# A change to a kernel

A Trainium2 kernel in raw Bass. Each change is traced through the code before it is run; then its result is given, and at the end why.

## The inputs

From the reference program:

~~~python
D_MODEL = 1024
BATCH = 1
SEQ = 256
DEPTH = 1
MEM_LEN = 256
NORM_EPS = 1e-6
SSD_HEAD_DIM = 64
SSD_HEADS = D_MODEL // SSD_HEAD_DIM
SSD_INNER = SSD_HEADS * SSD_HEAD_DIM
SSD_GROUPS = 4
SSD_HEADS_PER_GROUP = SSD_HEADS // SSD_GROUPS
SSD_STATE = 128
SSD_CONV = 4
SSD_CHUNK = 128
SSD_CONV_CH = SSD_INNER + 2 * SSD_GROUPS * SSD_STATE
FOX_HEAD_DIM = 128
FOX_HEADS = D_MODEL // FOX_HEAD_DIM
FOX_INNER = FOX_HEADS * FOX_HEAD_DIM
Q_BLOCK = 128
N_BRANCH = 2
IN_SPLITS = (SSD_INNER, SSD_CONV_CH, SSD_HEADS, FOX_INNER, FOX_INNER, FOX_INNER, FOX_HEADS, N_BRANCH * D_MODEL)
IN_COLS = sum(IN_SPLITS)
X_HEADS = 4
X_HEAD_DIM = D_MODEL // X_HEADS
N_EXPERTS = 32
TOP_K = 4
D_EXPERT = D_MODEL
SWIGLU_ALPHA = 1.702
SWIGLU_LIMIT = 7.0
EXPERT_BLOCK = 128
kernel_name = 'hybrid_ssd_fox_moe_layer'
~~~

The reference program's inputs, by name, type and shape:

~~~text
x: float32 [1, 256, 1024]
mem: float32 [1, 256, 1024]
norm_mix_g: float32 [1, 1024]
w_in: float32 [1, 1024, 8216]
conv_w: float32 [1, 4, 2048]
conv_b: float32 [1, 2048]
dt_bias: float32 [1, 16]
a_log: float32 [1, 16]
d_skip: float32 [1, 16]
ssd_norm_g: float32 [1, 1024]
w_ssd_branch: float32 [1, 1024, 1024]
b_forget: float32 [1, 8]
w_fox_branch: float32 [1, 1024, 1024]
b_gates: float32 [1, 2, 1024]
w_out: float32 [1, 1024, 1024]
norm_cross_g: float32 [1, 1024]
norm_mem_g: float32 [1, 1024]
w_cross_q: float32 [1, 1024, 1024]
w_cross_kv: float32 [1, 1024, 2048]
w_cross_o: float32 [1, 1024, 1024]
norm_ffn_g: float32 [1, 1024]
w_router: float32 [1, 1024, 32]
b_router: float32 [1, 32]
w_expert_in: float32 [1, 32, 1024, 2048]
b_expert_in: float32 [1, 32, 2048]
w_expert_out: float32 [1, 32, 1024, 1024]
b_expert_out: float32 [1, 32, 1024]
norm_final_g: float32 [1024]
~~~

## The kernel

This version passes the check below. Parts that the changes do not touch are left out, as marked.

~~~python
from contextlib import ExitStack
import numpy as np
import concourse.bass as bass
from concourse import mybir
D = 1024
S = 256
P = 128
KT = D // P
TB = S // P
SSD_H, SSD_P = 16, 64
SSD_G = 4
FOX_H = 8
X_H, X_D = 4, 256
NE, TOPK = 32, 4
DE = 1024
SLOTS = 64
MAX_EXTRA = S // SLOTS - 1
MAX_ITEMS = NE + TOPK * S // SLOTS
# ... lines 19 to 25 stand in the diff
NO_SLOT = 4096.0
MASKED = -1e30
NO_LOGIT = -3e38
TABLES_AT = 2
SPARED, AHEAD = 3, 14
FOX_SCALE = 128 ** -0.5
X_SCALE = X_D ** -0.5
C_Z, C_XBC, C_DT, C_Q, C_K, C_V, C_F, C_G = 0, 1024, 3072, 3088, 4112, 5136, 6160, 6168
def layer_program(nc, x, mem, norm_mix_g, w_in, conv_w, conv_b, dt_bias, a_log, d_skip, ssd_norm_g,
# ... lines 35 to 42 left out
    def add(name, w, col0, *numbers):
# ... lines 44 to 46 left out
    add("xbc", win, C_XBC, *range(8))
    add("z", win, C_Z, *range(4))
    add("q", win, C_Q, *range(4))
    add("k", win, C_K, *range(4))
    add("v", win, C_V, *range(4))
    add("gate", win, C_G, *range(8))
    add("ssd", w_ssd[0], 0, *range(4))
    add("fox", w_fox[0], 0, *range(4))
    add("ck", w_ckv[0], 0, 0)
    add("out", w_out[0], 0, *range(4))
    add("ck", w_ckv[0], 0, 1, 2, 3)
    add("cq", w_cq[0], 0, *range(4))
    add("cv", w_ckv[0], D, *range(4))
    add("co", w_co[0], 0, *range(4))
# ... lines 61 to 63 left out
    def unit(name, n):
        return next(u for u, (a, b, _) in enumerate(units) if (a, b) == (name, n))
# ... lines 66 to 74 left out
    with ExitStack() as ctx:
        def sb(name, shape, dt=f32):
            return ctx.enter_context(nc.sbuf_tensor(name, shape, dt))
        def sem(name):
            return ctx.enter_context(nc.semaphore(name))
        PAGE = 2048
        arena = sb("arena", [P, 25 * PAGE])
        arena_at = nc.sbuf_base - 4 * 25 * PAGE
        def page(n, count=PAGE, at=0):
            return arena[:, n * PAGE + at:n * PAGE + at + count]
        def tiles(ap, n):
            return ap.rearrange("p (c t) -> p c t", c=n)
        def rounded(name, first, shape):
            return nc.alloc_sbuf_tensor_at(name, shape, f32r, offset=arena_at + 4 * PAGE * first)
        xin = tiles(page(0), TB)
        memin = tiles(page(1), TB)
        xb = tiles(page(2, 16 * 260), 16)
        cbm = tiles(page(4, 1536, 64), SSD_G)
        PT = page(4, 384, 64)
        xc = tiles(page(5, 2 * PAGE), 16)
        zs = tiles(page(8), KT)
        xdt = tiles(page(9), TB)
        qT, kT, V = tiles(page(0), KT), tiles(page(1), KT), tiles(page(7), TB)
        dm = [page(2, 384, 384 * j) for j in range(4)]
        ytmp = [page(3, 256, 256 * j) for j in range(2)]
        gate = tiles(page(2, 2 * PAGE), 16)
        merged = tiles(page(5), KT)
        mtmp = tiles(page(0), KT)
        ft = [page(4, 384, 448 + 384 * j) for j in range(2)]
        negc = page(4, 384, 1216)
        kxT, Vx, qx = tiles(page(6), KT), tiles(page(7), TB), tiles(page(20), KT)
        xp = [page(21, 512, 512 * j) for j in range(2)]
        xPT = page(21, 512, 1024)
        w_raw = nc.alloc_sbuf_tensor_at("w_raw", [P, 2, KT, 256], f32, offset=arena_at + 4 * PAGE * 14)
# ... lines 109 to 112 left out
        for name, first in (("A", 16), ("B", 18), ("C", 8)):
            splits[name] = [rounded(f"{name}_{part}", first + j, [P, KT, S]) for j, part in enumerate(("hi", "lo"))]
# ... lines 115 to 122 left out
        xgs, xgT, glu = (w_at(512 * j, 512) for j in range(3))
# ... lines 124 to 126 left out
        outsb = tiles(page(1), TB)
# ... lines 128 to 141 left out
        W_AT = (0, 2, 4, 6, 8, 10, 14, 16, 18, 20, 23)
# ... lines 143 to 175 left out
        def table(n, rows=P):
            at = [next(table_at) for _ in range(n)][0]
# ... lines 178 to 180 left out
        lg, em, msk = (by_block(table(1)) for _ in range(3))
# ... lines 182 to 194 left out
        further = slice(NE, NI)
        sel = wrt[:, 0:4, :].rearrange("p k n -> p (k n)")
        i8 = sb("i8", [P, TB, 8], u32)
        smal = sb("smal", [P, TB, 4])
        ec = sb("ec", [NE, 8])
        meta = sb("meta", [1, NI + 1], i32)
        ps = ctx.enter_context(nc.psum_tensor("ps", [P, 8, 512], f32))
# ... lines 202 to 210 left out
        pool_chain, dve_chain, act_chain = sem("pool_chain"), sem("dve_chain"), sem("act_chain")
# ... lines 212 to 234 left out
        gate_sig = sem("gate_sig")
        x_psum, x_max, x_exp, x_norm = sem("x_psum"), sem("x_max"), sem("x_exp"), sem("x_norm")
        xpt_psum, xpt_copied, xo_psum, ox_hi, ox_lo = (sem("xpt_psum"), sem("xpt_copied"),
                                                       sem("xo_psum"), sem("ox_hi"), sem("ox_lo"))
        tok_psum, tok_ready = sem("tok_psum"), sem("tok_ready")
# ... lines 240 to 255 stand in the diff
        h_psum, glu_ready, sig_ready, act_ready = (sem("h_psum"), sem("glu_ready"),
                                                   sem("sig_ready"), sem("act_ready"))
        xg_psum, xg_copied, xgt_psum, xgt_ready = (sem("xg_psum"), sem("xg_copied"),
                                                   sem("xgt_psum"), sem("xgt_ready"))
        sgt_psum, sgt_ready, at_psum, at_ready = (sem("sgt_psum"), sem("sgt_ready"),
# ... lines 261 to 268 stand in the diff
                return n // CHUNKS, n % CHUNKS
            return ((NE - 2, 0), (NE - 2, 1), (NE - 1, 0), (NE - 1, 1), (NE - 2, 2), (NE - 1, 2))[n - last]
        def e_source(n, h):
            i, s = e_at(n)
            if s < 2:
                return w_ein[0, i, 512 * s:512 * (s + 1), :].rearrange("(p h c) n -> p h (c n)", h=2, c=2)[:, h, :]
# ... lines 275 to 278 left out
        def e_half(n, h):
            return page(W_AT[e_slot(n, h)], 2 * PAGE)
        def e_free(n, h):
            i, s = e_at(n)
            if s == 0:
                return e_used, 4 * i + h + 1
            if h:
# ... lines 286 to 292 stand in the diff
                b_ = e_slot(n_, h_) - (0 if by_half(n_) else h_)
                if n_ < PIECES and (h_ == 0 or by_half(n_)):
                    filled[b_] += 32 if 2 * n_ + h_ <= 12 and 2 * n_ + h_ != SPARED else 16
                loads[n_, h_] = (e_loaded[b_], filled[b_])
        def whole(engine, expert, s, quad):
            to = page(W_AT[2 * quad], 4 * PAGE)
# ... lines 299 to 302 left out
            engine.dma_start(to, source).then_inc(e_loaded[2 * quad], 16)
        block = ctx.enter_context(nc.Block())
        @block.sync
        def _(sp_):
            for half in range(2):
                cols = slice(512 * half, 512 * (half + 1))
                sp_.dma_start(xin[:, :, cols], x[0][:, cols].rearrange("(b p) d -> p b d", p=P)).then_inc(ld_xs[half], 16)
# ... lines 310 to 313 left out
            def piece(m, k):
                n, h, cols = m // 2, m % 2, slice(PAGE * k, PAGE * (k + 1))
                sp_.dma_start(e_half(n, h)[:, cols], e_source(n, h)[:, cols]).then_inc(e_loaded[e_slot(n, h)], 16)
# ... lines 317 to 359 left out
            sp_.dma_start(e_half(*ahead_of)[:, PAGE:2 * PAGE], e_source(*ahead_of)[:, PAGE:2 * PAGE]).then_inc(ahead_loaded, 16)
# ... lines 361 to 367 left out
            sp_.dma_start(spare, e_source(SPARED // 2, SPARED % 2)[:, PAGE:2 * PAGE]).then_inc(spare_loaded, 16)
# ... lines 369 to 375 left out
            for n in range(CHUNKS, CHUNKS * NE):
                for h in range(2):
# ... lines 378 to 385 left out
                        sp_.wait_ge(*e_free(0, m - 11))
                        piece(m, 1)
                        continue
                    if by_half(n) or h:
                        sp_.wait_ge(*e_free(was // 2, was % 2))
                    if m == AHEAD:
# ... lines 392 to 399 stand in the diff
                    elif h:
                        whole(sp_, *e_at(n), b // 2)
                if n == 5 * CHUNKS:
                    sp_.wait_ge(item_psum, 1)
                    sp_.dma_start(b2[0:NE, :], b_eout[0]).then_inc(ld_b2, 16)
            sp_.wait_ge(meta_ready, 1)
            sp_.wait_ge(item_ready, 1)
            n_items = sp_.value_load(meta[0:1, NI:NI + 1], min_val=NE, max_val=MAX_ITEMS)
            with sp_.If(n_items > NE):
                with sp_.Fori(NE, n_items) as i:
                    e = sp_.value_load(meta[0:1, bass.ds(i, 1)], min_val=0, max_val=NE - 1)
                    sp_.wait_ge(y_psum, i)
# ... lines 412 to 420 stand in the diff
        def _(pool):
            done = [0]
            def link(ins):
                done[0] += 1
                ins.then_inc(pool_chain, 1)
                pool.wait_ge(pool_chain, done[0])
# ... lines 427 to 429 left out
            done[0] = 3
# ... lines 431 to 433 left out
            nc.gpsimd.memset(c_d[:, :], 1.0 / D).then_inc(consts, 1)
# ... lines 435 to 442 left out
            link(nc.gpsimd.iota(iotai[:, :, :], pattern=[[0, 2], [1, NI]], base=0, channel_multiplier=0))
            nc.gpsimd.tensor_copy(iota[:, :, :], iotai[:, :, :]).then_inc(consts, 1)
            link(nc.gpsimd.iota(rowi[:, :], pattern=[[0, 1]], base=0, channel_multiplier=1))
# ... lines 446 to 449 left out
            for g in range(4):
                rows = slice(32 * g, 32 * (g + 1))
# ... lines 452 to 454 left out
            link(nc.gpsimd.memset(halves[:, :], 0.0))
            for h in range(2):
                rows = slice(64 * h, 64 * (h + 1))
                link(nc.gpsimd.memset(halves[rows, rows], 1.0))
            nc.gpsimd.tensor_scalar(islot[:, :, :], iota[:, :, :], -NO_SLOT, None, ALU.add).then_inc(pool_chain, 1)
            for b in range(2):
                nc.gpsimd.tensor_scalar(ifurther[:, b, :], iota[0:NE, 0, :], float(b - NE), None, ALU.add).then_inc(pool_chain, 1)
            for b in range(MAX_EXTRA):
                nc.gpsimd.memset(fulls[:, b:b + 1], float(SLOTS * (b + 1))).then_inc(pool_chain, 1)
            done[0] += 3 + MAX_EXTRA
            pool.wait_ge(pool_chain, done[0])
            pool.wait_ge(ld_small, 16 * 8)
            for j in range(2):
                rows = slice(64 * j, 64 * (j + 1))
# ... lines 469 to 471 left out
            nc.gpsimd.tensor_tensor(wrt[:, :, :], wrt[:, :, :],
                                    prm[:, G_FFN:G_FFN + KT].unsqueeze(2).to_broadcast([P, KT, NE]),
                                    ALU.mult).then_inc(wrt_ready, 1)
            pool.wait_ge(cb_ready, SSD_G)
            def group_squares(g):
                pool.wait_ge(gsq, 2 * g + 2)
                nc.gpsimd.tensor_tensor(sq[:, 2 * g, :], sq[:, 2 * g, :], sq[:, 2 * g + 1, :], ALU.add).then_inc(gsq_summed, 1)
            for h in range(SSD_H):
# ... lines 480 to 482 left out
                nc.gpsimd.tensor_tensor(dm[h % 4], dm[h % 4], cbm[:, h // 4, :], ALU.mult).then_inc(s_mt, 1)
            group_squares(3)
            for n in range(2):
                for pair in (1, 2):
                    pool.wait_ge(squared, 4 * n + pair + 1)
                    link(nc.gpsimd.tensor_tensor(sq[:, 0:2, :], sq[:, 0:2, :], sq[:, 2 * pair:2 * pair + 2, :], ALU.add))
                nc.gpsimd.tensor_tensor(sq[:, 0, :], sq[:, 0, :], sq[:, 1, :], ALU.add).then_inc(sq_summed, 1)
        @block.tensor
        def _(pe):
# ... lines 492 to 596 left out
            for j in range(4):
                tb, half = j // 2, j % 2
                pe.wait_ge(xc_ready, 4 * (half + 1))
# ... lines 600 to 791 left out
            mm(ps[0:NE, 3, 0:1], msk[:, 1, :], tri[:, P:P + 1], start=False, stop=True).then_inc(cnt_psum, 1)
            keep_clock(2, 1)
            def offsets():
                pe.wait_ge(extra_ready, 1)
                mm(ps[0:NE, 3, 0:1], tri[0:NE, 0:NE], ec[:, 1:2], start=True, stop=True)
                mm(ps[0:1, 3, 1:2], tri[0:NE, P:P + 1], ec[:, 1:2], start=True, stop=True).then_inc(off_psum, 1)
            def further_rows():
# ... lines 799 to 804 left out
                last.then_inc(ptr_psum, 1)
            def further_items():
                pe.wait_ge(ptr_ready, 2)
# ... lines 808 to 816 left out
            def gather(i1):
                pe.wait_ge(sel_ready, 2 * i1)
                for tb in range(TB):
                    for half in range(2):
                        last = mm(ps[64 * half:64 * (half + 1), 2, :], sel[:, 64 * tb:64 * (tb + 1)],
                                  xtok[:, tb, 512 * half:512 * (half + 1)], start=(tb == 0), stop=(tb == TB - 1))
                last.then_inc(xg_psum, 1)
            def gathered_transposes(i1):
                first = type(i1) is int and i1 == 1
                pe.wait_ge(xg_copied, i1 + (0 if first else 1))
                for m in range(4):
                    if first and m == 2:
                        last.then_inc(xgt_psum, 1)
                        pe.wait_ge(xg_copied, 2)
                    bank, at = (3, 2 * P + m * P) if first and m < 2 else (2, m * P)
                    last = nc.tensor.transpose(ps[:, bank, at:at + P], xgs[:, m:512:4], idn)
                last.then_inc(xgt_psum, 1)
            def scatter(each=None):
                for tb in range(TB):
                    for half in range(2):
                        rows = slice(64 * half, 64 * (half + 1))
                        last = mm(ps[:, 4 + 2 * tb + half, :], sgT[rows, tb * P:(tb + 1) * P], ys[rows, :],
                                  start=False, stop=bool(each), skip_group_check=True)
                    if each:
                        last.then_inc(each, 1)
                return last
# ... lines 843 to 845 left out
            gather(1)
# ... lines 847 to 851 left out
            gathered_transposes(1)
            def weights_in(i, parts):
                first = type(i) is int and i == 0
                pe.wait_ge(xgt_ready, i + (1 if first else 2))
                for s in range(2):
                    for h in range(2):
                        if first and (s, h) == (0, 1):
                            pe.wait_ge(xgt_ready, 2)
                        w, loaded = parts[2 * s + h]
                        if loaded:
                            pe.wait_ge(*loaded)
                        for c in range(2):
                            w_c = w[:, PAGE * c:PAGE * (c + 1)]
                            if c and type(i) is int and (i, s, h) == (0, 1, 1):
                                w_c = spare
                                pe.wait_ge(spare_loaded, 16)
                            elif c and type(i) is int and (i, s, h) == (2, 1, 0):
                                pe.wait_ge(ahead_loaded, 16)
                            for b in range(2):
                                for half in range(2):
                                    columns = w_c[:, b * DE:(b + 1) * DE].rearrange("p (q a m) -> p q a m", a=2, m=4)
                                    last = mm(ps[64 * half:64 * (half + 1), b, :], xg_cols[:, 2 * h + c, s, :],
                                              columns[:, :, half, :], start=False, stop=(s + h + c == 3), skip_group_check=True)
                            if type(i) is int and (i, s, c) == (0, 0, 0):
                                last.then_inc(first_page, 1)
                        last.then_inc(h_psum if s + h == 2 else e_used, 1)
                        if type(i) is int and i == TABLES_AT:
                            if (s, h) == (0, 1):
                                pe.wait_ge(y_ready, i)
                                further_rows()
                            elif (s, h) == (1, 0):
                                further_items()
            def scattered(i):
                if type(i) is int and i == 0:
                    return
                pe.wait_ge(y_ready, i)
                pe.wait_ge(sgt_ready, i)
                scatter()
            def gates(i):
                pe.wait_ge(sg_ready, 2 * i + 2)
                if type(i) is int and i == TABLES_AT:
                    pe.wait_ge(item_ready, 1)
                for tb in range(TB):
                    last = nc.tensor.transpose(ps[:, 3, tb * P:(tb + 1) * P], sg[:, tb * P:(tb + 1) * P], idn)
                last.then_inc(sgt_psum, 1)
            def acts(i):
                pe.wait_ge(act_ready, i + 1)
                for m in range(4):
                    last = nc.tensor.transpose(ps[:, 0, m * P:(m + 1) * P], lin[:, m:512:4], idn)
                last.then_inc(at_psum, 1)
            def next_bias(i):
                pe.wait_ge(selb_ready, i + 2)
                bias(1)
                pe.wait_ge(at_ready, i + 1)
                bias(0)
            def weights_out(i, parts):
                pe.wait_ge(at_ready, i + 1)
                for h in range(2):
                    w, loaded = parts[4 + h]
                    if loaded:
                        pe.wait_ge(*loaded)
                    for c in range(4):
                        last = out_pass(at_cols, 3, w, h, c)
                    last.then_inc((e_used, y_psum)[h], 1)
            def out_pass(cols, bank, w, h, c):
                for half in range(2):
                    at = D * c + 512 * half
                    last = mm(ps[64 * half:64 * (half + 1), bank, :], cols[:, c, h, :], w[:, at:at + 512],
                              start=(h + c == 0), stop=(h + c == 4))
                return last
            def item(i, parts):
                weights_in(i, parts)
                scattered(i)
                gather(i + 2)
                gates(i)
                acts(i)
                gathered_transposes(i + 2)
# ... lines 929 to 938 stand in the diff
                scattered(i)
                gather(i + 2)
                gates(i)
                acts(i)
                gathered_transposes(i + 2)
                next_bias(i)
                weights_in(i + 1, parts_of(i + 1))
                pe.wait_ge(sgt_ready, i + 1)
# ... lines 947 to 949 left out
                acts(i + 1)
                out_piece(0, at_cols, 3, 2)
                out_piece(0, at_cols, 3, 3).then_inc(y_psum, 1)
                pe.wait_ge(at_ready, i + 2)
                out_piece(1, xg_cols, 2, 0)
                scattered(i + 1)
                gates(i + 1)
                for k in range(1, 4):
# ... lines 958 to 963 stand in the diff
                for s in range(CHUNKS):
                    n = place[i, s]
                    for h in range(2):
                        own = n < PIECES and (h == 0 or by_half(n))
                        out.append((e_half(n, h), loads[n, h] if own else None))
                return out
            def expert(i):
                item(i, parts_of(i))
# ... lines 972 to 978 left out
            looped = BY_HALF // CHUNKS
# ... lines 980 to 983 left out
            n_items = pe.value_load(meta[0:1, NI:NI + 1], min_val=NE, max_val=MAX_ITEMS)
# ... lines 985 to 987 left out
                   start=False, stop=False, skip_group_check=True)
            with pe.Fori(first, first + 4) as group:
                for k in range(5):
                    item(5 * group + (looped - 5 * first + k), five_parts(group, first, looped + k))
            for i in range(looped + 20, NE - 2):
# ... lines 993 to 1007 stand in the diff
            done = [0]
            def link(ins):
                done[0] += 1
                ins.then_inc(act_chain, 1)
                act.wait_ge(act_chain, done[0])
            def squares(n, src):
                for tb in range(TB):
                    A(page(21, D, D * tb), src[:, tb, :], ACT.Square, accum_out=smal[:, tb, 2:3]).then_inc(tr_squared, 1)
            def root(n):
# ... lines 1017 to 1020 left out
                if n < 2:
                    A(st[:, :], smal[:, :, 2], ACT.Sqrt, scale=1.0 / D, bias=eps[:, :]).then_inc(ms_root, 1)
# ... lines 1023 to 1029 left out
            def split_tile(u, j):
# ... lines 1031 to 1034 left out
                A(w_hi[:, p % 4, :, :], raw_w[u % 2][:, :, j * P:(j + 1) * P], ACT.Copy).then_inc(w_hi_ready, 1)
# ... lines 1036 to 1038 left out
            def split_pair(name, src, dst, ready, count, step, j):
                act.wait_ge(ready, count + step * (j + 1))
                A(dst[0][:, 2 * j:2 * j + 2, :], src[:, 2 * j:2 * j + 2, :], ACT.Copy).then_inc(a_hi_ready, 1)
# ... lines 1042 to 1048 left out
            def drain(name, n):
# ... lines 1050 to 1055 left out
                if name == "xbc":
                    ins = A(xb[:, 2 * n:2 * n + 2, 4:4 + S], two, ACT.Copy)
                elif name == "z":
                    ins = A(zs[:, 2 * n:2 * n + 2, :], two, ACT.Silu)
                elif name == "q":
                    ins = A(qT[:, 2 * n:2 * n + 2, :], two, ACT.Copy, scale=FOX_SCALE)
                elif name == "cq":
                    ins = A(qx[:, 2 * n:2 * n + 2, :], two, ACT.Copy, scale=X_SCALE)
# ... lines 1064 to 1081 left out
            for half in range(2):
                act.wait_ge(ld_xs[half], 16)
# ... lines 1084 to 1088 left out
            for n in range(8):
# ... lines 1090 to 1097 left out
                for c in (2 * n, 2 * n + 1):
                    A(xc[:, c, :], xb[:, c, 1:1 + S], ACT.Copy, scale=prm[:, CW + c:CW + c + 1]).then_inc(conv_begun, 1)
# ... lines 1100 to 1104 left out
            A(df_part, ps[:, 5, 0:S], ACT.Copy).then_inc(parts_copied, 1)
# ... lines 1106 to 1123 left out
            for h in range(SSD_H + 3):
# ... lines 1125 to 1129 left out
                if h >= 3 and h % 2 == 1:
                    c = (h - 3) // 2
                    act.wait_ge(gated, c + 1)
                    A(sq[:, c, :], zs[:, c, :], ACT.Square).then_inc(gsq, 1)
            def exps(h):
                act.wait_ge(f_score, 4 * h + 4)
                t = ft[h % 2]
                A(t[:, 0:P], t[:, 0:P], ACT.Exp, bias=mx[:, h % 2, 0:1], accum_out=rsum[:, h % 2, 0:1]).then_inc(f_exp, 1)
                A(t[:, P:384], t[:, P:384], ACT.Exp, bias=mx[:, h % 2, 1:2], accum_out=rsum[:, h % 2, 1:2]).then_inc(f_exp, 1)
# ... lines 1139 to 1147 left out
            for h in range(1, FOX_H + 1):
# ... lines 1149 to 1157 left out
                A(PT, ps[:, 3, 0:384], ACT.Copy).then_inc(pt_copied, 1)
# ... lines 1159 to 1162 left out
                A(C_[0][:, y, :], ps[:, 5, 0:S], ACT.Copy).then_inc(yf_hi, 1)
# ... lines 1164 to 1169 left out
            for n in range(4):
# ... lines 1171 to 1175 left out
                A(A_[0][:, 2 * n:2 * n + 2, :], merged[:, 2 * n:2 * n + 2, :], ACT.Copy).then_inc(a_hi_ready, 1)
            step("ck", 0)
            act.wait_ge(ld_b1, 64)
            for h in range(2):
                rows = slice(64 * h, 64 * (h + 1))
                A(b1p[rows, :, :].rearrange("p b (q m) -> p b q m", m=4),
                  b1raw[rows, :, :].rearrange("p b (q h m) -> p b q h m", h=2, m=4)[:, :, :, h, :], ACT.Copy).then_inc(b1_rounded, 1)
            def pair_square(name, n):
                act.wait_ge(dve_drained, drained(unit(name, n))[1])
                A(sq[:, 2 * n:2 * n + 2, :], hT[:, 2 * n:2 * n + 2, :], ACT.Square).then_inc(squared, 1)
# ... lines 1186 to 1197 left out
            for h in range(X_H + 1):
                y = h - 1
                if h < X_H:
# ... lines 1201 to 1203 left out
                    for b in range(TB):
                        A(xp[h % 2][:, S * b:S * (b + 1)], ps[:, 6 + h % 2, S * b:S * (b + 1)], ACT.Exp,
                          bias=mx[:, h % 2, b:b + 1], accum_out=rsum[:, h % 2, b:b + 1]).then_inc(x_exp, 1)
                if h >= 1:
# ... lines 1208 to 1210 left out
                    A(xPT, ps[:, 3, :], ACT.Copy).then_inc(xpt_copied, 1)
                if h < X_H:
                    step("cv", h)
                if h >= 1:
                    act.wait_ge(xo_psum, y + 1)
                    A(A_[0][:, 2 * y:2 * y + 2, :].rearrange("p a b -> p (a b)"), ps[:, 4 + y % 2, :], ACT.Copy).then_inc(ox_hi, 1)
            step("co", 0)
            for n in range(4):
                if n < 3:
                    step("co", n + 1)
                if n == 2:
                    act.wait_ge(parts_psum, 2)
                    A(lg_part, ps[:, 0, P:P + S], ACT.Copy).then_inc(parts_copied, 1)
                pair_square("co", n)
            root(3)
            def tokens(tb):
                for half in range(2):
                    act.wait_ge(tok_psum, 2 * half + 2)
                    A(xtok[:, tb, 512 * half:512 * (half + 1)], ps[:, 4 + 2 * tb + half, :], ACT.Copy,
                      scale=st[:, tb:tb + 1]).then_inc(tok_ready, 1)
# ... lines 1231 to 1234 left out
            for tb in range(TB):
                A(em[:, tb, :], lg[:, tb, :], ACT.Exp, bias=smal[:, tb, 0:1]).then_inc(ex_ready, 1)
            def gathered_half(row, q):
                return row.rearrange("p (j m) -> p j m", m=4)[:, :, 2 * q:2 * q + 2]
            def gathered_copy(i1):
                act.wait_ge(xg_psum, i1)
                A(xgs, ps[:, 2, :], ACT.Copy).then_inc(xg_copied, 1)
            act.wait_ge(xg_psum, 1)
            for q in range(2):
                A(gathered_half(xgs, q), gathered_half(ps[:, 2, :], q), ACT.Copy).then_inc(xg_copied, 1)
            act.wait_ge(meta_ready, 1)
            n_items = act.value_load(meta[0:1, NI:NI + 1], min_val=NE, max_val=MAX_ITEMS)
            def sigmoid(i):
                act.wait_ge(glu_ready, i + 1)
                A(sig, glu, ACT.Sigmoid, scale=ALPHA).then_inc(sig_ready, 1)
            def gates(i):
                act.wait_ge(sgt_psum, i + 1)
                A(sgT, ps[:, 3, 0:S], ACT.Copy).then_inc(sgt_ready, 1)
            def acts(i, to=actT):
                act.wait_ge(at_psum, i + 1)
                A(to, ps[:, 0, :], ACT.Copy).then_inc(at_ready, 1)
            def result(i, bank=3):
                act.wait_ge(y_psum, i + 1)
                A(ys, ps[:, bank, :], ACT.Copy).then_inc(y_ready, 1)
            def item(i):
                sigmoid(i)
                gathered_copy(i + 2)
                gates(i)
                acts(i)
                result(i)
            for i in range(TABLES_AT):
                item(i)
            act.wait_ge(ptr_psum, 1)
            A(posT[:, :], ps[0:NE, 3, 0:S], ACT.Copy).then_inc(ptr_ready, 1)
            A(gtT[:, :], ps[0:NE, 3, S:2 * S], ACT.Copy).then_inc(ptr_ready, 1)
            act.wait_ge(item_psum, 1)
            act.wait_ge(gt_ready, 1)
            A(ipos[:, :, further], ps[:, 3, 256:320].rearrange("p (a b) -> p a b", a=2), ACT.Copy)
            A(igate[:, :, further], ps[:, 3, 320:384].rearrange("p (a b) -> p a b", a=2), ACT.Copy)
            A(meta[0:1, 0:NI], ps[0:1, 3, 384:384 + NI], ACT.Copy).then_inc(item_ready, 1)
            with act.Fori(TABLES_AT, NE - 2) as i:
                item(i)
            sigmoid(NE - 2)
            gathered_copy(NE)
            gates(NE - 2)
            acts(NE - 2)
            sigmoid(NE - 1)
            A(warm, eps[:, :], ACT.Sqrt)
            acts(NE - 1, xgT)
            result(NE - 2)
            gates(NE - 1)
            result(NE - 1, 2)
            with act.If(n_items > NE):
# ... lines 1288 to 1304 stand in the diff
            done = [0]
            def link(ins):
                done[0] += 1
                ins.then_inc(dve_chain, 1)
                dve.wait_ge(dve_chain, done[0])
            def inverse(n):
                dve.wait_ge(ms_root, n + 1)
                V_.reciprocal(st[:, :], st[:, :]).then_inc(st_ready, 1)
            def split_act(name, src, dst, j):
                dve.wait_ge(a_hi_ready, SPLIT[name] + j + 1)
                pair = slice(2 * j, 2 * j + 2)
                V_.tensor_tensor(dst[1][:, pair, :], src[:, pair, :], dst[0][:, pair, :].bitcast(f32),
                                 ALU.subtract).then_inc(a_lo_ready, 1)
            def apply_norm(n, src, dst, gain, name=None, pair=None):
                dve.wait_ge(ms_rows, n + 1)
                for c in range(KT):
                    ins = V_.scalar_tensor_tensor(out=dst[:, c, :], in0=src[:, c, :],
                                                  scalar=prm[:, gain + c:gain + c + 1],
                                                  in1=ps[:, 3, 0:S],
                                                  op0=ALU.mult, op1=ALU.mult)
# ... lines 1325 to 1355 left out
            def drain(name, n):
# ... lines 1357 to 1362 left out
                pair = slice(2 * n, 2 * n + 2)
# ... lines 1364 to 1371 left out
                elif name == "ssd":
                    ins = V_.tensor_tensor(merged[:, pair, :], two, gate[:, pair, :], ALU.mult)
                elif name == "fox":
                    link(V_.tensor_tensor(mtmp[:, pair, :], two, gate[:, 8 + 2 * n:10 + 2 * n, :], ALU.mult))
                    ins = V_.tensor_tensor(merged[:, pair, :], merged[:, pair, :], mtmp[:, pair, :], ALU.add)
                else:
                    ins = V_.tensor_tensor(hT[:, pair, :], hT[:, pair, :], two, ALU.add)
# ... lines 1379 to 1390 left out
            def conv(n):
                pair = (2 * n, 2 * n + 1)
                for tap in range(1, 4):
                    for c in pair:
                        if tap == 1:
                            dve.wait_ge(conv_begun, c + 1)
                        else:
                            dve.wait_ge(dve_chain, done[0] - 1 if tap == 2 or c == pair[0] else done[0])
                        ins = V_.scalar_tensor_tensor(out=xc[:, c, :], in0=xb[:, c, 1 + tap:1 + tap + S],
                                                      scalar=prm[:, CW + 16 * tap + c:CW + 16 * tap + c + 1],
                                                      in1=xc[:, c, :], op0=ALU.mult, op1=ALU.add)
                        if tap < 3:
                            ins.then_inc(dve_chain, 1)
# ... lines 1404 to 1431 left out
            for j in range(4):
                tb, half = j // 2, j % 2
                dve.wait_ge(xdt_psum, j + 1)
                V_.tensor_tensor(xdt[:, tb, 512 * half:512 * (half + 1)].rearrange("p (h e) -> p h e", e=64),
                                 ps[:, 4 + j, :].rearrange("p (h e) -> p h e", e=64),
                                 dt[:, tb, 8 * half:8 * half + 8].unsqueeze(2).to_broadcast([P, 8, 64]),
                                 ALU.mult).then_inc(xdt_ready, 1)
# ... lines 1439 to 1442 left out
            for g in range(SSD_G):
                dve.wait_ge(cb_psum, g + 1)
                V_.tensor_tensor(cbm[:, g, :], ps[:, 4 + g, 0:384], tri[:, :], ALU.mult).then_inc(cb_ready, 1)
# ... lines 1446 to 1448 left out
            for h in range(SSD_H + 3):
# ... lines 1450 to 1460 left out
                if h >= 3 and h % 2 == 1:
                    c = (h - 3) // 2
                    dve.wait_ge(sy_psum, 2 * c + 2)
                    V_.scalar_tensor_tensor(out=ytmp[c % 2], in0=xc[:, c, :], scalar=dsk[:, c:c + 1],
                                            in1=ps[:, 6 + c % 2, 0:S], op0=ALU.mult, op1=ALU.add).then_inc(y_read, 1)
                    dve.wait_ge(y_read, c + 1)
                    V_.tensor_tensor(zs[:, c, :], ytmp[c % 2], zs[:, c, :], ALU.mult).then_inc(gated, 1)
            def scores(h):
# ... lines 1469 to 1479 left out
                V_.scalar_tensor_tensor(out=t[:, 0:P], in0=sc[:, 0:P], scalar=actok[:, 0, r:r + 1], in1=negc[:, 0:P],
                                        op0=ALU.add, op1=ALU.add).then_inc(f_score, 1)
                V_.scalar_tensor_tensor(out=t[:, P:384], in0=sc[:, P:384], scalar=actok[:, 1, r:r + 1],
                                        in1=negc[:, P:384], op0=ALU.add, op1=ALU.add).then_inc(f_score, 1)
# ... lines 1484 to 1486 left out
            def probabilities(h):
# ... lines 1488 to 1490 left out
                V_.tensor_scalar(t[:, 0:P], t[:, 0:P], rinv[:, h % 2, 0:1], None, ALU.mult).then_inc(f_norm, 1)
                V_.tensor_scalar(t[:, P:384], t[:, P:384], rinv[:, h % 2, 1:2], None, ALU.mult).then_inc(f_norm, 1)
# ... lines 1493 to 1501 left out
            for c in range(KT):
                g = c // 2
                V_.scalar_tensor_tensor(out=zs[:, c, :], in0=zs[:, c, :], scalar=prm[:, G_SSD + c:G_SSD + c + 1],
                                        in1=ps[:, 3 + 2 * (g // 2), (g % 2) * S:(g % 2) * S + S],
                                        op0=ALU.mult, op1=ALU.mult).then_inc(y_normed, 1)
# ... lines 1507 to 1536 left out
            for h, at in enumerate((32, 96)):
                rows = slice(at, at + 32)
# ... lines 1539 to 1543 left out
            link(last)
# ... lines 1545 to 1550 left out
            def norm_pair(j):
                for c in (2 * j, 2 * j + 1):
                    ins = V_.scalar_tensor_tensor(out=uT[:, c, :], in0=hT[:, c, :], scalar=prm[:, G_CROSS + c:G_CROSS + c + 1],
                                                  in1=ps[:, 3, 0:S], op0=ALU.mult, op1=ALU.mult)
# ... lines 1555 to 1569 left out
            for h in range(X_H + 1):
                if h < X_H:
# ... lines 1572 to 1575 left out
                    link(V_.reciprocal(rinv[:, h % 2, :], rsum[:, h % 2, :]))
                    for b in range(TB):
                        t = xp[h % 2][:, S * b:S * (b + 1)]
                        V_.tensor_scalar(t, t, rinv[:, h % 2, b:b + 1], None, ALU.mult).then_inc(x_norm, 1)
# ... lines 1580 to 1591 left out
            for tb in range(TB):
                last = V_.scalar_tensor_tensor(out=lg[:, tb, :], in0=ps[:, 0, 2 * NE + NE * tb:2 * NE + NE * (tb + 1)], scalar=st[:, tb:tb + 1],
                                               in1=brt[:, :], op0=ALU.mult, op1=ALU.add)
            link(last)
            for tb in range(TB):
                last = V_.max(v8[:, tb, :], lg[:, tb, :])
            link(last)
            link(V_.memset(v8[:, :, TOPK:8], NO_LOGIT))
            for tb in range(TB):
                last = V_.match_replace(taken[:, tb, :], v8[:, tb, :], lg[:, tb, :], NO_LOGIT)
            link(last)
            last = V_.tensor_tensor(msk[:, :, :], taken[:, :, :], lg[:, :, :], ALU.not_equal)
            V_.tensor_scalar(smal[:, :, 0], v8[:, :, 0], -1.0, None, ALU.mult).then_inc(top_ready, 1)
# ... lines 1605 to 1609 left out
            def bias_row(i):
                V_.tensor_scalar(selb[:, :], halves[:, :], pe1x[:, bass.ds(i, 1)], None, ALU.mult).then_inc(selb_ready, 1)
            def gathered_columns(i1):
                dve.wait_ge(xgt_psum, i1 + 1)
                V_.tensor_tensor(xgT.rearrange("p (m a j) -> p m a j", m=4, a=2),
                                 ps[:, 2, :].rearrange("p (m a j) -> p m a j", m=4, a=2),
                                 prm[:, 136:144].rearrange("p (m a) -> p m a", m=4).unsqueeze(3).to_broadcast([P, 4, 2, SLOTS]),
                                 ALU.mult).then_inc(xgt_ready, 1)
            dve.wait_ge(pos_psum, 1)
# ... lines 1619 to 1626 stand in the diff
            link(V_.tensor_copy(ec[:, 0:1], ps[0:NE, 3, 0:1]))
            V_.scalar_tensor_tensor(out=ec[:, 4:4 + MAX_EXTRA], in0=fulls[:, :], scalar=ec[:, 0:1], in1=tri[0:NE, P:P + MAX_EXTRA],
                                    op0=ALU.is_lt, op1=ALU.mult, accum_out=ec[:, 1:2]).then_inc(extra_ready, 1)
            for q in range(2):
                dve.wait_ge(xgt_psum, q + 1)
                V_.tensor_tensor(xgT[:, q * S:(q + 1) * S].rearrange("p (m a j) -> p m a j", m=2, a=2),
                                 ps[:, 3 - q, S:2 * S].rearrange("p (m a j) -> p m a j", m=2, a=2),
                                 prm[:, 136 + 4 * q:140 + 4 * q].rearrange("p (m a) -> p m a", m=2).unsqueeze(3).to_broadcast([P, 2, 2, SLOTS]),
                                 ALU.mult).then_inc(xgt_ready, 1)
            dve.wait_ge(extra_ready, 1)
            dve.wait_ge(off_psum, 1)
            V_.tensor_scalar(meta[0:1, NI:NI + 1], ps[0:1, 3, 1:2], float(NE), None, ALU.add).then_inc(meta_ready, 1)
            V_.tensor_copy(ec[:, 3:4], ps[0:NE, 3, 0:1])
            link(V_.tensor_tensor(ec[:, 2:3], ps[0:NE, 3, 0:1], ec[:, 1:2], ALU.subtract))
            link(V_.tensor_scalar(pe2[:, :], ifurther[:, 0, :], ec[:, 3:4], None, ALU.is_lt))
            link(V_.scalar_tensor_tensor(out=pe2[:, :], in0=ifurther[:, 0, :], scalar=ec[:, 2:3], in1=pe2[:, :],
                                         op0=ALU.is_ge, op1=ALU.mult))
            V_.scalar_tensor_tensor(out=pb2[:, :], in0=ifurther[:, 1, :], scalar=ec[:, 2:3], in1=pe2[:, :],
                                    op0=ALU.subtract, op1=ALU.mult)
            V_.tensor_tensor(pe1[:, :], pe2[:, :], ident[0:NE, 0:NI], ALU.add).then_inc(table_ready, 1)
# ... lines 1647 to 1650 left out
            for tb in range(TB):
                last = V_.scalar_tensor_tensor(out=gt[:, tb, :], in0=em[:, tb, :], scalar=1.0, in1=msk[:, tb, :],
                                               op0=ALU.mult, op1=ALU.mult, accum_out=smal[:, tb, 1:2])
            link(last)
            link(V_.reciprocal(smal[:, :, 1], smal[:, :, 1]))
            for tb in range(TB):
                last = V_.tensor_scalar(gt[:, tb, :], gt[:, tb, :], smal[:, tb, 1:2], None, ALU.mult)
# ... lines 1658 to 1660 left out
            n_items = dve.value_load(meta[0:1, NI:NI + 1], min_val=NE, max_val=MAX_ITEMS)
            def item(i):
                dve.wait_ge(xg_psum, i + 1)
                selection(i + 1, i + 2)
                for tb in range(TB):
                    V_.tensor_scalar(sg[:, P * tb:P * (tb + 1)], islot[:, :, :].rearrange("p a b -> p (a b)"),
                                     ipos[:, tb, bass.ds(i, 1)], igate[:, tb, bass.ds(i, 1)],
                                     ALU.is_equal, ALU.mult).then_inc(sg_ready, 1)
                dve.wait_ge(h_psum, i + 1)
                V_.tensor_scalar(glu, ps[:, 0, :], LIMIT, None, ALU.min).then_inc(glu_ready, 1)
                V_.tensor_scalar(lin, ps[:, 1, :], LIMIT, -LIMIT, ALU.min, ALU.max).then_inc(dve_chain, 1)
                dve.wait_ge(dve_chain, 2 * i + (done[0] + 1))
                V_.scalar_tensor_tensor(out=lin, in0=lin, scalar=1.0, in1=glu, op0=ALU.add, op1=ALU.mult).then_inc(dve_chain, 1)
                dve.wait_ge(dve_chain, 2 * i + (done[0] + 2))
                dve.wait_ge(sig_ready, i + 1)
                V_.tensor_tensor(lin, lin, sig, ALU.mult).then_inc(act_ready, 1)
                bias_row(i + 1)
            for i in range(TABLES_AT + 1):
                item(i)
                gathered_columns(i + 2)
            dve.wait_ge(item_ready, 1)
            with dve.Fori(TABLES_AT + 1, NE - 1) as i:
                item(i)
                gathered_columns(i + 2)
            item(NE - 1)
            with dve.If(n_items > NE):
                gathered_columns(NE + 1)
# ... lines 1688 to 1693 stand in the diff
            for tb in range(TB):
                dve.wait_ge(f_root, tb + 1)
                V_.reciprocal(smal[:, tb, 1:2], smal[:, tb, 3:4]).then_inc(f_inverse, 1)
                dve.wait_ge(f_inverse, tb + 1)
                for half in range(tb, 2):
                    cols = slice(512 * half, 512 * (half + 1))
                    V_.scalar_tensor_tensor(out=outsb[:, tb, cols], in0=ps[:, 4 + 2 * tb + half, :], scalar=smal[:, tb, 1:2],
                                            in1=gfin[:, cols], op0=ALU.mult, op1=ALU.mult).then_inc(out_ready, 1)
# ... lines 1702 to 1705 left out
def kernel(**inputs):
# ... lines 1707 to 1714 left out
    args.append(nc.dram_tensor("out_h", (1, S, D), mybir.dt.float32, kind="ExternalOutput").ap())
# ... lines 1716 to 1718 left out
~~~

## The check

Each version is built for the chip and then run in the instruction-level simulator with its race detector on. The run must end, and the outputs must be finite and agree with the reference within bounds. A version can fail by a data race, a semaphore race, a deadlock, NaN or inf, wrong values, a read of memory that it has not written, or a refusal by the build. The simulator fills memory that was never written with NaN and refuses most reads of bytes that still belong to an earlier tile.

## Change 1, to the kernel above

~~~diff
--- before.py
+++ after.py
@@ -19,7 +19,7 @@
 NI = 64
 CHUNKS = 3
 BY_HALF = 21
-LAST_TWO = CHUNKS * (NE - 2)
+LAST_HALVES = CHUNKS * (NE - 3)
 PIECES = CHUNKS * NE - 2
 EPS = 1e-6
 LIMIT, ALPHA = 7.0, 1.702
@@ -240,16 +240,15 @@
         wrt_ready, pos_psum, gt_ready = sem("wrt_ready"), sem("pos_psum"), sem("gt_ready")
         lg_psum, top_ready, ex_ready, msk_ready = (
             sem("lg_psum"), sem("top_ready"), sem("ex_ready"), sem("msk_ready"))
-        cnt_psum, extra_ready, off_psum, posm_ready, ptr_psum, ptr_ready = (
-            sem("cnt_psum"), sem("extra_ready"), sem("off_psum"), sem("posm_ready"),
-            sem("ptr_psum"), sem("ptr_ready"))
+        cnt_psum, extra_ready, off_psum, ptr_psum, ptr_ready = (
+            sem("cnt_psum"), sem("extra_ready"), sem("off_psum"), sem("ptr_psum"), sem("ptr_ready"))
         table_ready, item_psum, item_ready, meta_ready = (
             sem("table_ready"), sem("item_psum"), sem("item_ready"), sem("meta_ready"))
         ld_b1, ld_b2 = sem("ld_b1"), sem("ld_b2")
         b1_rounded, b1_ready = sem("b1_rounded"), sem("b1_ready")
         ld_g = sem("ld_g")
         e_loaded = [sem(f"e_loaded{b}") for b in range(len(W_AT))]
-        last_loaded = [[sem(f"last_loaded{b}_{k}") for k in range(4)] for b in range(2)]
+        last_loaded = [[sem(f"last_loaded{b}_{k}") for k in range(4 + b)] for b in range(2)]
         e_used, first_page = sem("e_used"), sem("first_page")
         spare_loaded, ahead_loaded = sem("spare_loaded"), sem("ahead_loaded")
         sel_ready, sg_ready, selb_ready = sem("sel_ready"), sem("sg_ready"), sem("selb_ready")
@@ -261,8 +260,8 @@
                                                   sem("at_psum"), sem("at_ready"))
         y_psum, y_ready = sem("y_psum"), sem("y_ready")
         f_inverse, f_ahead = sem("f_inverse"), sem("f_ahead")
-        acc_done, f_sq, f_root, out_ready, stored = (sem("acc_done"), sem("f_sq"), sem("f_root"),
-                                                     sem("out_ready"), sem("stored"))
+        acc_done, acc_more, f_root, out_ready, stored = (sem("acc_done"), sem("acc_more"), sem("f_root"),
+                                                         sem("out_ready"), sem("stored"))
         def e_at(n):
             last = CHUNKS * (NE - 2)
             if n < last:
@@ -286,7 +285,7 @@
                 return (h_psum, y_psum)[s - 1], i + 1
             return e_used, 4 * i + 2 + s
         def by_half(n):
-            return n < BY_HALF or n >= LAST_TWO
+            return n < BY_HALF or n >= LAST_HALVES
         filled, loads = [0] * 11, {}
         for n_ in range(CHUNKS * NE):
             for h_ in range(2):
@@ -392,8 +391,9 @@
                         piece(m, 0)
                         continue
                     if n >= PIECES:
-                        for k in range(2):
-                            cols = slice(PAGE * k, PAGE * (k + 1))
+                        ends = (0, PAGE, PAGE + D, 2 * PAGE) if n > PIECES and h else (0, PAGE, 2 * PAGE)
+                        for k in range(len(ends) - 1):
+                            cols = slice(ends[k], ends[k + 1])
                             sp_.dma_start(e_half(n, h)[:, cols], e_source(n, h)[:, cols]).then_inc(last_loaded[n - PIECES][2 * h + k], 16)
                     elif by_half(n):
                         sp_.dma_start(e_half(n, h), e_source(n, h)).then_inc(e_loaded[b], 16)
@@ -412,9 +412,9 @@
                     for s in range(CHUNKS):
                         whole(sp_, e, s, s)
             for tb in range(TB):
-                for half in range(2):
+                for half in range(tb, 2):
                     cols = slice(512 * half, 512 * (half + 1))
-                    sp_.wait_ge(out_ready, 4 if tb else half + 1)
+                    sp_.wait_ge(out_ready, 2 * tb + half + 1 - tb)
                     sp_.dma_start(out[0, tb * P:(tb + 1) * P, cols], outsb[:, tb, cols]).then_inc(stored, 16)
             sp_.wait_ge(stored, 16 * 2 * TB)
         @block.gpsimd
@@ -929,10 +929,23 @@
                 next_bias(i)
                 pe.wait_ge(sgt_ready, i + 1)
                 weights_out(i, parts)
+            def further_item(i, parts):
+                weights_in(i, parts)
+                gather(i + 2)
+                gates(i)
+                acts(i)
+                gathered_transposes(i + 2)
+                next_bias(i)
+                pe.wait_ge(sgt_ready, i + 1)
+                weights_out(i, parts)
+                pe.wait_ge(y_ready, i + 1)
+                scatter(acc_more)
             def last_two(i):
                 def out_piece(b, cols, bank, k):
                     pe.wait_ge(last_loaded[b][k], 16)
                     for c in (2 * (k % 2), 2 * (k % 2) + 1):
+                        if (b, k, c) == (1, 3, 3):
+                            pe.wait_ge(last_loaded[1][4], 16)
                         last = out_pass(cols, bank, e_half(PIECES + b, k // 2), k // 2, c)
                     return last
                 weights_in(i, parts_of(i))
@@ -958,6 +971,8 @@
                     last = out_piece(1, xg_cols, 2, k)
                 last.then_inc(y_psum, 1)
                 pe.wait_ge(sgt_ready, i + 2)
+                pe.wait_ge(y_ready, i + 2)
+                scatter(acc_done)
             place = {e_at(n): n for n in range(CHUNKS * NE)}
             def parts_of(i):
                 out = []
@@ -993,15 +1008,12 @@
                 expert(i)
             last_two(NE - 2)
             with pe.If(n_items > NE):
-                pe.wait_ge(y_ready, NE)
                 gather(NE + 1)
                 gathered_transposes(NE + 1)
                 next_bias(NE - 1)
                 with pe.Fori(NE, n_items) as i:
-                    item(i, [(page(W_AT[2 * s + h], 2 * PAGE), None if h else (e_loaded[2 * s], 16 * i + (filled[2 * s] - 16 * (NE - 1))))
-                             for s in range(CHUNKS) for h in range(2)])
-            pe.wait_ge(y_ready, n_items)
-            scatter(acc_done)
+                    further_item(i, [(page(W_AT[2 * s + h], 2 * PAGE), None if h else (e_loaded[2 * s], 16 * i + (filled[2 * s] - 16 * (NE - 1))))
+                                     for s in range(CHUNKS) for h in range(2)])
         @block.scalar
         def _(act):
             A = nc.scalar.activation
@@ -1288,17 +1300,19 @@
                 gathered_copy(NE + 1)
                 with act.Fori(NE, n_items) as i:
                     item(i)
+                    act.wait_ge(acc_more, 2 * i - 2 * (NE - 1))
                 A(warm, eps[:, :], ACT.Sqrt)
             for tb in range(TB):
                 act.wait_ge(acc_done, tb + 1)
                 if tb:
                     act.wait_ge(f_ahead, 1)
-                A(outsb[:, tb, :], ps[:, 4 + 2 * tb:6 + 2 * tb, :].rearrange("p a b -> p (a b)"), ACT.Square,
-                  accum_out=smal[:, tb, 2:3]).then_inc(f_sq, 1)
-                act.wait_ge(f_sq, tb + 1)
+                link(A(outsb[:, tb, :], ps[:, 4 + 2 * tb:6 + 2 * tb, :].rearrange("p a b -> p (a b)"), ACT.Square,
+                       accum_out=smal[:, tb, 2:3]))
                 A(smal[:, tb, 3:4], smal[:, tb, 2:3], ACT.Sqrt, scale=1.0 / D, bias=eps[:, :]).then_inc(f_root, 1)
             act.wait_ge(f_inverse, 2)
-            A(outsb[:, 1, 0:512], xgs, ACT.Copy, scale=smal[:, 1, 1:2]).then_inc(out_ready, 1)
+            A(outsb[:, 1, 0:512], xgs, ACT.Copy, scale=smal[:, 1, 1:2]).then_inc(act_chain, 1)
+            act.wait_ge(act_chain, done[0] + 1)
+            act.dma_start(out[0, P:2 * P, 0:512], outsb[:, 1, 0:512]).then_inc(stored, 16)
         @block.vector
         def _(dve):
             V_ = nc.vector
@@ -1619,8 +1633,9 @@
             dve.wait_ge(msk_ready, 1)
             V_.scalar_tensor_tensor(out=posm, in0=msk[:, :, :], scalar=-(NO_SLOT + 1.0),
                                     in1=ps[:, 0, 0:2 * NE].rearrange("p (a b) -> p a b", a=2),
-                                    op0=ALU.mult, op1=ALU.add).then_inc(posm_ready, 1)
-            dve.wait_ge(posm_ready, 1)
+                                    op0=ALU.mult, op1=ALU.add).then_inc(dve_chain, 1)
+            done[0] += 1
+            dve.wait_ge(dve_chain, done[0])
             selection(0, 1)
             bias_row(0)
             dve.wait_ge(cnt_psum, 1)
@@ -1688,6 +1703,7 @@
                 with dve.Fori(NE, n_items) as i:
                     item(i)
                     gathered_columns(i + 2)
+                    dve.wait_ge(acc_more, 2 * i - 2 * (NE - 1))
             dve.wait_ge(ld_g, 16)
             dve.wait_ge(acc_done, 2)
             V_.tensor_tensor(xgs, ps[:, 6, :], gfin[:, 0:512], ALU.mult).then_inc(f_ahead, 1)
~~~

### Trace

**Step 1. The hunks in order.**
- `LAST_TWO` = 90 becomes `LAST_HALVES` = 87. `by_half` now also covers n = 87..89, expert 29's three chunks.
- `posm_ready` and `f_sq` go, `acc_more` comes, and `last_loaded[1]` gets a fifth semaphore.
- The SP load of n = 95, h = 1 is cut into three column ranges.
- The SP stores become (0,0), (0,1), (1,1) with new `out_ready` values.
- PE gets `further_item`. `out_piece` gets one more wait. `last_two` ends with `scatter(acc_done)`, and the tail scatter goes.
- ACT waits on `acc_more` in its further loop, uses `link` for the squares, and stores one block of `out` by its own DMA.
- DVE orders `posm` by `dve_chain` and waits on `acc_more` in its further loop.

**Step 2. Semaphore count and lost names.** Two are removed and two are added, so the total is unchanged. Every printed use of `LAST_TWO`, `posm_ready` and `f_sq` is rewritten. Uses in lines left out cannot be seen.

**Step 3. Halves for expert 29.** Do the load counts still match? `filled` and `loads` are built with the same `by_half`. For n = 87 each half adds 16 to its own slot's count, where the whole load added 16 to the even slot only. SP issues `sp_.dma_start(e_half(n, h), e_source(n, h)).then_inc(e_loaded[b], 16)` per half. On PE, `own` is true for both halves, so `parts_of(29)` carries a wait for each. Expert 29 is outside the `five_parts` loop: `looped` = 7, the loop covers experts 7 to 26, and `range(looped + 20, NE - 2)` gives 27, 28 and 29, all static. Even slots keep their totals, so the further loop's `filled[2 * s]` base is also unchanged.

**Step 4. Is a half overwritten while still read?** The definitions of `was` and `e_slot` are left out. Five quads are visible in `W_AT` (0, 4, 8, 14, 18), which suggests n = 87 follows n = 82, expert 27, s = 1. `e_free(82, 0)` is `e_used` ≥ 4·27+3 = 111. PE increments `e_used` at (0,0), (0,1), (1,0) and the first half of `weights_out`, so 111 is the end of (1,0), the reader of that half. `e_free(82, 1)` is `h_psum` ≥ 28, after (1,1). The skill page on TensorE states that MATMULs complete in program order, so these counts cover the reads. PE needs only loads up to n = 86 to finish expert 28, so SP's waits close no cycle.

**Step 5. Last piece in three.** The conditional parses as `(0, PAGE, PAGE + D, 2 * PAGE) if (n > PIECES and h)`. PIECES = 94, so only n = 95, h = 1 takes it: columns 0..2048, 2048..3072 and 3072..4096, on semaphores 2, 3 and 4. For h = 0 they are 0 and 1. On PE, k = 3 waits on `[1][3]`, then c = 2 reads 2048..3072. At `(b, k, c) == (1, 3, 3)` it waits on `[1][4]`, then reads 3072..4096. The ranges match, and for b = 0 the tuple never compares equal.

**Step 6. `posm`.** `.then_inc(dve_chain, 1)`, `done[0] += 1` and a wait on `done[0]` are what `link` does. `item` waits on `2 * i + (done[0] + 1)`. Later links also move `done[0]`, and no printed link stands between `item(0)` and the last item, so the base holds. If PE's `further_rows` reads `posm`, that is ordered by `sel_ready`, since selections come after this wait.

**Step 7. PE tail, no further item.** `last_two(30)` waits on `sgt_ready` ≥ 32 and `y_ready` ≥ 32, then scatters. ACT's `result(NE - 1, 2)` produces `y_ready` 32 and `gates(NE - 1)` produces `sgt_ready` 32, both before ACT's `If`. `acc_done` reaches 2. The old code did the same after its `If`.

**Step 8. PE tail, further items.** Does `further_item` lose a wait that `scattered(i)` supplied? It waited on `y_ready` i and `sgt_ready` i.
- - Before i = 32, `gather(33)` writes bank 2, last read by `result(31, 2)`. `y_ready` ≥ 32 in `last_two` stands before it.
- `gates(32)` writes bank 3, last read by `result(30)`, so the same wait covers it.
- At i = 33, the previous trip ended with `pe.wait_ge(y_ready, i + 1)`, which is 33, before its scatter. Bank 3 is free.
- `gather(i + 2)` writes bank 2 after `weights_in` waited on `xgt_ready` i + 2, the DVE read of that bank.
- `sgT` is rewritten after `sgt_psum` i + 1, and `ys` after `y_psum` i + 1. Both follow the preceding scatter in PE order.

No lost order appears.

**Step 9. Accumulating after `stop=True`.** `scatter(acc_more)` uses `start=False` on banks 4 to 7 after `scatter(acc_done)` ended with stop. The skill page on PSUM says `last_mm` has no observable effect and the bits stay set, so the products add. `skip_group_check=True` stands on the call.

**Step 10. `acc_done` now fires early. Can ACT or DVE read too soon?** In both loops the wait is `2 * i - 2 * (NE - 1)`: 2 at i = 32, 4 at i = 33, and 2·(n_items − 32) at the last. PE adds 2 per trip. So Square and the `xgs` product come after the last scatter. That order also covers `outsb` on page 1, where further weights lie, and `xgs`, whose last transposes precede the scatter. For deadlock: trip i of PE needs `selb_ready` i + 2, `sg_ready` 2 * i + 2 and `y_ready` i + 1, all given by DVE and ACT before their `acc_more` wait. `weights_in(i)` needs `gathered_columns(i + 1)`, from the trip before. Nothing circles. The expression uses a subtraction on a loop register. The printed Fori waits use only `+`, but nothing shown forbids it.

**Step 11. ACT end.** `link` around Square orders `smal[:, tb, 2:3]` before the Sqrt. The two links are unrolled outside any loop, so `done[0]` is exact. The Copy increments `act_chain` and ACT waits on `done[0] + 1` before its DMA, so the DMA reads landed bytes. Scale `smal[:, 1, 1:2]` is covered by `f_inverse` ≥ 2, and `xgs` by `f_ahead`. An ACT-issued DMA is legal HWDGE.

**Step 12. Stores.** DVE gives `out_ready` 1, 2, 3 for (0,0), (0,1), (1,1). SP waits on tb + half + 1: 1, 2, 3. ACT no longer increments it, so one engine does. `stored` gets 3·16 from SP and 16 from ACT = 64 = `16 * 2 * TB`. Only that full total is waited on, so mixing two queues cannot satisfy it early. All four blocks of `out` are covered once.

**Step 13. Weighing.** No fault was found. The riskiest access is the read of banks 4 to 7 after an early `acc_done`, closed by `wait_ge(acc_more, 2 * i - 2 * (NE - 1))` on both readers. Residual doubt lies in left-out uses of removed names, the slot lines and the subtraction. The forecast is a pass.

Verdict before the run: it passes the check (chance of passing: 88 in 100).

### Result

The version passed the check. It also gave the right result on a Trainium2 chip.

## Why change 1 passed

A near version failed with a data race:

~~~text
PsumBankConflict: PSUM bank conflict (core 0): Activation READ(ps) and the earlier DVE READ(ps) both use PSUM bank 6, partitions 0-31, and nothing orders them: the earlier instruction is DVE instruction #798 and engine Activation is only synchronized with DVE instructions through #796.
Prior Instruction I-7785 : DVE TensorTensor wait:S[acc_done]>=2 out=[dt.float32@arena_set+24576:[[51200, 128], [1, 512]]] in=[dt.float32@ps_set+3072:[[4096, 128], [1, 512]], dt.float32@gfin_set:[[1024, 128], [1, 512]]] op=AluOpType.mult  update:S[f_ahead]++1
[cut]
~~~

From that version to this one:

~~~diff
--- before.py
+++ after.py
@@ -1305,8 +1305,9 @@
             for tb in range(TB):
                 act.wait_ge(acc_done, tb + 1)
+                if tb:
+                    act.wait_ge(f_ahead, 1)
                 link(A(outsb[:, tb, :], ps[:, 4 + 2 * tb:6 + 2 * tb, :].rearrange("p a b -> p (a b)"), ACT.Square,
                        accum_out=smal[:, tb, 2:3]))
                 A(smal[:, tb, 3:4], smal[:, tb, 2:3], ACT.Sqrt, scale=1.0 / D, bias=eps[:, :]).then_inc(f_root, 1)
-            act.wait_ge(f_ahead, 1)
             act.wait_ge(f_inverse, 2)
             A(outsb[:, 1, 0:512], xgs, ACT.Copy, scale=smal[:, 1, 1:2]).then_inc(act_chain, 1)
~~~

The tightest place is the tail, where ACT and DVE both read PSUM bank 6. With `tb` = 1, ACT's Square reads `ps[:, 4 + 2 * tb:6 + 2 * tb, :]`, banks 6 and 7. DVE's `V_.tensor_tensor(xgs, ps[:, 6, :], gfin[:, 0:512], ALU.mult).then_inc(f_ahead, 1)` reads bank 6 as well. Both are released by `acc_done` reaching 2, so that semaphore orders neither before the other. The line that does is `act.wait_ge(f_ahead, 1)` under `if tb:`, ahead of the Square.

The near version had that wait after the loop, ahead of the final Copy only. Its message names exactly this pair: an Activation READ and the earlier DVE READ of bank 6, the DVE TensorTensor waiting on `acc_done` >= 2 and updating `f_ahead`. The rule is in the message and in the PSUM skill page, which counts reads against reads by two engines on one bank and quadrant as a collision. The later Copy still reads `xgs`; the earlier wait covers it.

On the further path, both engines wait for `2 * i - 2 * (NE - 1)` on `acc_more` before the tail, so the early `acc_done` releases no reader too soon. The store counts agree: 3·16 + 16 = 64.

The trace in hindsight. The forecast was right. Steps 10 to 12 carry it: they close the early `acc_done`, the chained Square and the store counts. The gap is bank 6. Step 11 cites `f_ahead` only for the Copy ("and `xgs` by `f_ahead`"); no step asks what orders ACT's Square against DVE's read of bank 6, the place where the near version failed. Step 13 closes banks 4 to 7 by `acc_more` alone, which orders both readers after PE but not against each other.

One detail of Step 8 is false: bank 3 is last read not by `result(30)` but by ACT's `gates(NE - 1)`, which comes after it. The waits on `sgt_ready` and `y_ready` at 32 in `last_two` cover that read too, so the step's conclusion stands. Step 4 rests on left-out `was` and `e_slot`, and its reuse of expert 27's quad is a guess from `W_AT`. The pass settles the doubts over removed names, the slot lines and the subtraction for this run's inputs.

To carry over. When a tail of PSUM reads on ACT and DVE is rearranged, check each pair of reads of one bank for a wait between the two engines; a shared wait on the producer orders neither against the other.
